# A change to a kernel

A Trainium2 kernel in raw Bass. Each change is traced through the code before it is run; then its result is given, and at the end why.

## The inputs

From the reference program:

~~~python
D_MODEL = 1024
BATCH = 1
SEQ = 1024
DEPTH = 1
GDN_HEADS = 8
GDN_HEAD_DIM = 128
GDN_WIDTH = GDN_HEADS * GDN_HEAD_DIM
SHORT_CONV = 4
CHUNK = 64
CONF_CH = D_MODEL
CONF_KERNEL = 31
N_EXPERTS = 64
TOP_K = 8
N_GROUPS = 8
TOPK_GROUPS = 4
EXPERT_FF = 256
SHARED_FF = 256
ROUTED_SCALE = 2.5
EXPERT_BLOCK = 128
DEEPNORM_ALPHA = (2 * DEPTH) ** 0.25
DEEPNORM_BETA = (8 * DEPTH) ** -0.25
EPS = 1e-6
N_IN = 4 * GDN_WIDTH + 2 * GDN_HEADS + 2 * CONF_CH + 2 * D_MODEL
kernel_name = "hybrid_gdn_conformer_moe_deepnorm"
_drawn_inputs = setup_inputs
def setup_inputs(seed: int = 0) -> dict:
    key = jax.random.key(seed)
    ks = jax.random.split(key, 26)
    L, D = DEPTH, D_MODEL
    f32 = jnp.float32
    def nrm(k, shape, scale):
        return jax.random.normal(k, shape, f32) * scale
    dt = jnp.exp(jax.random.uniform(ks[4], (L, GDN_HEADS), f32, jnp.log(1e-3), jnp.log(1e-1)))
    return {
        "x": nrm(ks[0], (BATCH, SEQ, D), 1.0),
        "w_in": nrm(ks[1], (L, D, N_IN), D ** -0.5),
        "conv_qkv": nrm(ks[2], (L, SHORT_CONV, 3 * GDN_WIDTH), SHORT_CONV ** -0.5),
        "a_log": jnp.log(jax.random.uniform(ks[3], (L, GDN_HEADS), f32, 1.0, 16.0)),
        "dt_bias": dt + jnp.log(-jnp.expm1(-dt)),
        "o_norm_g": 1.0 + nrm(ks[5], (L, GDN_HEAD_DIM), 0.02),
        "w_oa": nrm(ks[6], (L, GDN_WIDTH, D), GDN_WIDTH ** -0.5 * DEEPNORM_BETA),
        "dw_w": nrm(ks[7], (L, CONF_KERNEL, CONF_CH), CONF_KERNEL ** -0.5),
        "dw_b": nrm(ks[8], (L, CONF_CH), 0.02),
        "cln_g": 1.0 + nrm(ks[9], (L, CONF_CH), 0.02),
        "cln_b": nrm(ks[10], (L, CONF_CH), 0.02),
        "w_ob": nrm(ks[11], (L, CONF_CH, D), CONF_CH ** -0.5 * DEEPNORM_BETA),
        "w_o": nrm(ks[12], (L, D, D), D ** -0.5 * DEEPNORM_BETA),
        "ln1_g": 1.0 + nrm(ks[13], (L, D), 0.02),
        "ln1_b": nrm(ks[14], (L, D), 0.02),
        "w_router": nrm(ks[15], (L, D, N_EXPERTS), D ** -0.5),
        "router_bias": nrm(ks[16], (L, N_EXPERTS), 0.01),
        "w_gate_e": nrm(ks[17], (L, N_EXPERTS, D, EXPERT_FF), D ** -0.5),
        "w_up_e": nrm(ks[18], (L, N_EXPERTS, D, EXPERT_FF), D ** -0.5),
        "w_down_e": nrm(ks[19], (L, N_EXPERTS, EXPERT_FF, D), EXPERT_FF ** -0.5 * DEEPNORM_BETA),
        "w_sh_gate": nrm(ks[20], (L, D, SHARED_FF), D ** -0.5),
        "w_sh_up": nrm(ks[21], (L, D, SHARED_FF), D ** -0.5),
        "w_sh_down": nrm(ks[22], (L, SHARED_FF, D), SHARED_FF ** -0.5 * DEEPNORM_BETA),
        "ln2_g": 1.0 + nrm(ks[23], (L, D), 0.02),
        "ln2_b": nrm(ks[24], (L, D), 0.02),
    }
def setup_inputs(seed=0):
    import zlib
    import numpy as np
    out = dict(_drawn_inputs(seed))
    spreads = {}
    factors = {'o_norm_g': 4.456,
     'dw_b': 3.043,
     'cln_g': 4.027,
     'cln_b': 5.512,
     'ln2_g': 2.907,
     'ln2_b': 2.848}
    for name, (base, spread) in spreads.items():
        noise = np.random.default_rng([zlib.crc32(name.encode()), seed]).standard_normal(out[name].shape)
        drawn = base * np.exp(spread * noise) if base else spread * noise
        out[name] = __import__('jax').numpy.asarray(drawn.astype(out[name].dtype))
    for name, factor in factors.items():
        out[name] = (out[name] * factor).astype(out[name].dtype)
    return out
~~~

## The kernel

This version passes the check below. Parts that the changes do not touch are left out, as marked.

~~~python
from contextlib import ExitStack
import concourse.bass as bass
from concourse import mybir
F32 = mybir.dt.float32
F32R = mybir.dt.float32r
I32 = mybir.dt.int32
U32 = mybir.dt.uint32
ALU = mybir.AluOpType
ACT = mybir.ActivationFunctionType
AX = mybir.AxisListType
P = 128
S = 1024
# ... lines 13 to 15 left out
HALF = 512
H = 8
GH = 2
NG = H // GH
NPAIR = NT // 2
TAPS_S, TAPS_L = 4, 31
# ... lines 22 to 40 left out
def alone(eng, passed):
    eng.sem_inc(passed, 1)
class Kernel:
# ... lines 44 to 46 left out
    def sems(self, ctx, *names):
        out = [self.nc.alloc_semaphore(n) for n in names]
        self.stage_sems += out
        return out[0] if len(out) == 1 else out
# ... lines 51 to 55 left out
    def sb(self, ctx, name, shape, dt=F32):
        return ctx.enter_context(self.nc.sbuf_tensor(name, shape, dt))
    def ring(self, ctx, tag):
# ... lines 59 to 62 left out
        r["loaded"] = [self.sems(ctx, f"{tag}_loaded{j}") for j in range(2)]
        r["raw_free"], r["hi_ready"], r["w_ready"], r["w_free"] = self.sems(
# ... lines 65 to 79 left out
    def constants(self):
        nc, ctx, a = self.nc, self.ctx, self.a
        self.passed = nc.alloc_semaphore("passed")
        sb = self.sb
# ... lines 84 to 88 left out
        self.neg_mask = sb(ctx, "neg_mask", [P, P])
        self.lvl_mask = sb(ctx, "lvl_mask", [P, LEVELS, P])
        self.par = sb(ctx, "par", [P, KT, N_PAR])
        self.ong = sb(ctx, "ong", [P, 1])
        self.gcol_neg = sb(ctx, "gcol_neg", [P, NT, H])
        self.bcol = sb(ctx, "bcol", [P, NT, H])
        self.nbecol = sb(ctx, "nbecol", [P, NT, H])
        self.kdcol = sb(ctx, "kdcol", [P, NT, H])
        self.gc_d = nc.dram_tensor("gc_rows", (H, S), F32, kind="Internal").ap()
        self.be_d = nc.dram_tensor("beta_rows", (H, S), F32, kind="Internal").ap()
        self.o_d = nc.dram_tensor("o_rows", (D, S), F32, kind="Internal").ap()
# ... lines 100 to 106 stand in the diff
    def load_x(self):
        nc, a = self.nc, self.a
        with ExitStack() as ctx:
            sb = self.sb
            xtok = sb(ctx, "xtok", [P, NT, D])
            rows = sb(ctx, "par_rows", [N_PAR, D])
            junk = sb(ctx, "fill", [P, HALF, 2])
            wab = sb(ctx, "wab", [P, KT, P])
            wab_hi = sb(ctx, "wab_hi", [P, KT, P], F32R)
            wab_lo = sb(ctx, "wab_lo", [P, KT, P], F32R)
            dtb = sb(ctx, "dtb", [H, 1])
# ... lines 118 to 127 left out
            x_in = [self.sems(ctx, f"x_in{i}") for i in range(NT)]
            (par_in, wab_in, small_in, c_ready, xt_done, hi_done, lo_done, par_done, par_used,
             ab_hi, ab_lo, ab_done, fill_ready, out_done, dv, av, cols_done, beta_moved, gcol_done, gl_done) = self.sems(
# ... lines 131 to 136 left out
            def _(sp):
# ... lines 138 to 147 left out
                sp.dma_start(self.ong[:], a["o_norm_g"].rearrange("a n -> n a")).then_inc(small_in, 16)
# ... lines 149 to 160 left out
            def _(pool):
                g = nc.gpsimd
                chain = [0]
                def link(ins):
                    chain[0] += 1
                    ins.then_inc(c_ready, 1)
# ... lines 167 to 309 left out
    def w_in_tile(self, col):
        return self.a["w_in"][0, :, bass.ds(col, P)].rearrange("(k p) n -> p k n", p=P)
    def glu(self):
        nc = self.nc
        PAD = TAPS_L - 1
        with ExitStack() as ctx:
# ... lines 316 to 319 left out
            pj_done, pj_free, a_moved, b_sig, u_done, u_free, stored = self.sems(
# ... lines 321 to 323 left out
            def _(sp):
                sp.sem_inc(r["raw_free"], 2)
                with sp.Fori(0, KT) as c:
# ... lines 327 to 329 left out
            def _(pe):
                pe.sem_inc(r["w_free"], 2)
                pe.sem_inc(pj_free, 2)
                with pe.Fori(0, KT) as c:
# ... lines 334 to 340 left out
            def _(act):
# ... lines 342 to 363 left out
                with act.Fori(0, KT // 2 - 1) as c2:
# ... lines 365 to 369 left out
            def _(dve):
# ... lines 371 to 383 left out
                with dve.Fori(0, KT // 2 - 1) as c2:
# ... lines 385 to 389 left out
            def _(pool):
                pool.sem_inc(u_free, 2)
                with pool.Fori(0, KT // 2) as c2:
                    for b in range(2):
                        c = c2 * 2 + b
                        pool.wait_ge(u_done, c + 2)
                        alone(pool, self.passed)
                        pool.dma_start(self.u_d[bass.ds(c * P, P), :], u[b][:]).then_inc(stored, 16)
                        pool.wait_ge(stored, c * 16 + 16)
                        pool.sem_inc(u_free, 1)
    def delta_net(self):
# ... lines 401 to 408 stand in the diff
            zt = sq
            nxt = sb(ctx, "qkv_next", [P, 3, GH, S])
            cur = sb(ctx, "qkv_cur", [P, 3, GH, S])
# ... lines 412 to 418 stand in the diff
            atl = [sb(ctx, f"a_lvl{l}", [P, 4, P]) for l in range(NA)]
            xt, xx, yy = (sb(ctx, n, [P, 4, P]) for n in ("inv_t", "inv", "y_sb"))
            kbe, kd, vb = (sb(ctx, n, [P, 4, P]) for n in ("k_beta_e", "k_dec", "v_beta"))
            wt = xx
            st = sb(ctx, "state", [P, GH, P])
            ob, osq = (sb(ctx, n, [P, 4 * P]) for n in ("o_pair", "o_sq"))
            orn = osq
            vn = osq[:, 0:GH * P].rearrange("p (h t) -> p h t", h=GH)
            z_d = nc.dram_tensor("z_rows", (D, S), F32, kind="Internal").ap()
            pj = [ctx.enter_context(nc.psum_tensor(f"dn_pj{j}", [P, 2, HALF], F32)) for j in range(2)]
            ga, gb, gc, gd = (ctx.enter_context(nc.psum_tensor(f"dn_{n}", [P, 4, P], F32)) for n in "abcd")
            pj_done, pj_moved, conv_sem, silu_done, sq_done, ns_done, rn_done, n_scaled, z_ready, z_stored, cur_ready = \
                self.sems(ctx, "dn_pj_done", "dn_pj_moved", "dn_conv", "dn_silu", "dn_sq", "dn_ns_done", "dn_rn",
                          "dn_scaled", "dn_z_ready", "dn_z_stored", "dn_cur_ready")
            (slices_in, z_in, egc_done, kb_ready, qk_done, ld_ready, dt_done, at_ready, masked, kvt_done, kv_read,
             xt_t, xt_evac, x_upd, y_done, y_evac, z_done, w_done, w_evac, vn_done, vn_evac, o_done, o_read,
             ds_done, s_upd, osq_done, ss_done, orn_done, o_fin, o_stored, ld_sub, act_ln, zero_s) = self.sems(
                ctx, "slices_in", "zs_in", "egc_done", "kb_ready", "qk_done", "ld_ready", "dt_done", "at_ready",
# ... lines 437 to 443 stand in the diff
            KIND = (3, 0, 1, 2)
            CONV_TILE = 1 + 2 * TAPS_S
            FLAT = "p a b -> p (a b)"
            def after(eng, sem, value):
# ... lines 448 to 460 stand in the diff
                return G * 6 + 2 * (p - 1) + j
            @block.sync
            def _(sp):
                def tile(G, p, j):
                    after(sp, r["w_ready"], G * 8 + 2 * p + j - 1)
                    sp.dma_start(r["raw"][j][:], self.w_in_tile(KIND[p] * D + G * GH * P + j * P)
# ... lines 467 to 473 stand in the diff
                        sp.dma_start(dst[:], src[bass.ds(g * GH, GH), 2 * p * P:2 * (p + 1) * P]
                                     .partition_broadcast(P)).then_inc(slices_in, 16)
                def z_slice(g, p):
                    q = g * 4 + p
                    sp.wait_ge(o_fin, 1 + q)
                    sp.wait_ge(z_stored, g * 32 + 32)
# ... lines 480 to 491 stand in the diff
                                tile(g + 1, p + 1, j)
# ... lines 493 to 499 stand in the diff
                        tile(0, p, j)
                for j in range(2):
                    tile(1, 0, j)
                all_pairs(sp, solve)
            @block.tensor
            def _(pe):
                mm, tr = nc.tensor.matmul, nc.tensor.transpose
                def fill(G, p, s):
                    j, k = s // KT, s % KT
                    n = G * 8 + 2 * p + j
                    if k == 0:
                        pe.wait_ge(r["w_ready"], n + 1)
                        after(pe, pj_moved, n - 1)
# ... lines 513 to 515 left out
                def norm_sum(G, p, m):
                    pe.wait_ge(sq_done, G * 4 + 2 * (p - 1) + m // 2 + 1)
                    after(pe, rn_done, G * 8 + 4 * (p - 1) + m)
                    mm(gd[:].rearrange(FLAT), self.ones[:],
                       sq[m // 2][:, (m % 2) * HALF:(m % 2 + 1) * HALF], start=True, stop=True
                       ).then_inc(ns_done, 1)
                def solve(g, p, more, prev):
                    q = g * 4 + p
                    G = g + 1
                    steps = iter(range(2 * KT))
                    def f(n=1):
                        for _ in range(n if more else 0):
                            fill(G, p, next(steps))
                    def square_sum(q, bank):
                        pe.wait_ge(osq_done, q + 1)
                        mm(bank[:].rearrange(FLAT), self.ones[:], osq[:], start=True, stop=True).then_inc(ss_done, 1)
# ... lines 532 to 538 stand in the diff
                        last = mm(gb[:, u, :], cur[:, K, hh, tok(p, cc)], cur[:, Q, hh, tok(p, cc)], start=True, stop=True)
                    last.then_inc(qk_done, 1)
                    f()
                    pe.wait_ge(o_read, 1 + q)
                    pe.wait_ge(s_upd, 1 + 2 * q)
                    for u, (hh, cc) in enumerate(units):
                        tr(gc[:, u, :], cur[:, K, hh, tok(p, cc)], self.ident[:])
                    if p == 0:
                        pe.wait_ge(silu_done, g * 6 + 6)
                    for u, (hh, cc) in enumerate(units):
                        last = tr(gd[:, u, :], cur[:, V, hh, tok(p, cc)], self.ident[:])
                    last.then_inc(kvt_done, 1)
# ... lines 551 to 559 left out
                    for l in range(1, LEVELS):
                        if l == 1:
                            pe.wait_ge(xt_evac, q * 6 + 1)
                            pe.wait_ge(masked, 1 + q * 7 + 2)
                        else:
                            pe.wait_ge(x_upd, q * 7 + l)
                            pe.wait_ge(masked, 1 + q * 7 + l + 1)
# ... lines 567 to 573 left out
                        if more and p in (2, 3) and l <= 4:
                            if l == 1:
                                pe.wait_ge(act_ln, 1 + q)
# ... lines 577 to 593 left out
                    if prev:
                        pe.wait_ge(act_ln, 1 + q)
                    for cc in range(2):
                        s = q * 2 + cc
                        pe.wait_ge(s_upd, 1 + s)
                        if p == 0 and cc == 0:
                            pe.wait_ge(zero_s, g + 1)
                        for hh in range(GH):
# ... lines 602 to 606 left out
                        for hh in range(GH):
                            u = 2 * hh + cc
                            last = mm(gd[:, u, :], kd[:, u, :], vn[:, hh, :], start=True, stop=True)
                        for hh in range(GH):
                            u = 2 * hh + cc
                            mm(gc[:, u, :], st[:, hh, :], qd[:, hh, cc * P:(cc + 1) * P], start=True, stop=False)
                            last = mm(gc[:, u, :], vn[:, hh, :], qk[:, u, :], start=False, stop=True)
                        last.then_inc(o_done, 1)
                    if p == NPAIR - 1 and not more:
                        square_sum(q, ga)
                for p in range(NPAIR):
# ... lines 618 to 622 left out
                all_pairs(pe, solve)
            @block.scalar
            def _(act):
# ... lines 626 to 631 left out
                def tile_move(G, p, j):
# ... lines 633 to 635 left out
                    if p == 0:
                        after(act, n_scaled, G * 8)
                        A(zt[j][:], ps, ACT.Silu).then_inc(pj_moved, 1)
                    else:
                        after(act, conv_sem, conv_no(G, p, j) * (2 * TAPS_S) - 2 * TAPS_S)
                        A(rp[j][:, PAD:PAD + S], ps, ACT.Copy).then_inc(pj_moved, 1)
                    hi(G * 4 + p + 1, j, n + 1)
                def tile_silu(G, p, j):
# ... lines 644 to 647 left out
                    if p == 3:
                        act.wait_ge(kvt_done, 1 + G * 4)
# ... lines 650 to 657 left out
                        A(sq[j][:], nxt[:, KIND[p], j, :], ACT.Square).then_inc(sq_done, 1)
                def norm(G, p, m):
                    i = G * 8 + 4 * (p - 1) + m
                    act.wait_ge(ns_done, i + 1)
                    A(sq[m // 2][:, m % 2 * HALF:(m % 2 + 1) * HALF], gd[:].rearrange(FLAT), ACT.Ln, bias=self.eps[:]
                      ).then_inc(rn_done, 1)
                def norm_exp(G, p):
                    act.wait_ge(rn_done, G * 8 + 4 * p)
                    for j in range(2):
                        A(sq[j][:], sq[j][:], ACT.Exp, scale=-0.5).then_inc(rn_exp, 1)
                def squares(q):
# ... lines 669 to 674 stand in the diff
                    act.wait_ge(act_ln, 1 + q + 1)
                    A(orn[:], orn[:], ACT.Exp, scale=-0.5).then_inc(orn_done, 1)
                def cur_k(g):
                    act.wait_ge(n_scaled, g * 8 + 8)
                    act.wait_ge(kvt_done, 1 + g * 4)
                    A(cur[:, K], nxt[:, K], ACT.Copy).then_inc(cur_ready, 1)
# ... lines 681 to 686 stand in the diff
                    A(egc[:].rearrange(FLAT), gcb[:].rearrange(FLAT), ACT.Exp).then_inc(egc_done, 1)
                    act.wait_ge(ld_ready, 1 + q + 1)
                    A(dt[:].rearrange(FLAT), ld[:].rearrange(FLAT), ACT.Exp).then_inc(dt_done, 1)
                    if prev:
                        if p == 0:
                            tile_silu(g, 3, 1)
                        squares(q - 1)
                        if more and p > 0:
                            tile_silu(G, p - 1, 0)
                            tile_move(G, p - 1, 1)
# ... lines 697 to 702 stand in the diff
                        A(yy[:].rearrange(FLAT), ga[:].rearrange(FLAT), ACT.Copy).then_inc(y_evac, 1)
                        if l > 1:
                            A(xt[:].rearrange(FLAT), gc[:].rearrange(FLAT), ACT.Copy).then_inc(xt_evac, 1)
# ... lines 706 to 711 stand in the diff
                        if more and l == 4:
                            tile_move(G, p, 0)
                        if more and l == 6 and p == 3:
                            cur_k(G)
                    act.wait_ge(w_done, q + 1)
                    A(wt[:].rearrange(FLAT), ga[:].rearrange(FLAT), ACT.Copy).then_inc(w_evac, 1)
                    if more and p == 3:
                        tile_move(G, p, 1)
                    for cc in range(2):
                        act.wait_ge(vn_done, q * 2 + cc + 1)
                        A(vn, gb[:].rearrange("p (h c) t -> p h c t", c=2)[:, :, cc, :], ACT.Copy).then_inc(vn_evac, 1)
                        if more and p == 3 and cc == 0:
                            tile_silu(G, p, 0)
                    if p == NPAIR - 1 and not more:
# ... lines 726 to 730 left out
                for p in range(NPAIR):
# ... lines 732 to 740 left out
                all_pairs(act, solve)
            @block.vector
            def _(dve):
                v = nc.vector
                tt, stt = v.tensor_tensor, v.scalar_tensor_tensor
# ... lines 746 to 748 left out
                def conv(G, p, j, part=range(-1, TAPS_S)):
# ... lines 750 to 755 left out
                    if 0 in part:
                        dve.wait_ge(pj_moved, n + 1)
                        if p == 1 and j == 0:
                            after(dve, cur_ready, G * 2)
                        if p == 3:
                            after(dve, silu_done, G * 6)
                    for t in part:
                        if t < 0:
                            continue
                        w = self.par[:, bass.ds(G * GH + j, 1), R_SC + t * 3 + KIND[p]]
                        for hf in range(2):
                            acc = nxt[:, KIND[p], j, hf * HALF:(hf + 1) * HALF]
                            src = rp[j][:, hf * HALF + t:hf * HALF + t + HALF]
                            if t == 0:
                                ins = v.tensor_scalar(acc, src, w, None, ALU.mult)
                            else:
                                dve.wait_ge(conv_sem, base + 2 * t + hf - 1)
                                ins = stt(out=acc, in0=src, scalar=w, in1=acc, op0=ALU.mult, op1=ALU.add)
                            ins.then_inc(conv_sem, 1)
# ... lines 775 to 779 left out
                def k_beta(q, g, p):
# ... lines 781 to 783 left out
                    after(dve, qk_done, q)
                    tt(kb[:], cur[:, K, :, 2 * p * P:2 * (p + 1) * P], beb[:], ALU.mult).then_inc(kb_ready, 1)
                def cur_q(g):
                    dve.wait_ge(n_scaled, g * 8 + 8)
                    dve.wait_ge(kvt_done, 1 + g * 4)
                    v.tensor_scalar(cur[:, Q], nxt[:, Q], float(P) ** -0.5, None, ALU.mult).then_inc(cur_ready, 1)
                def finish(q):
                    dve.wait_ge(orn_done, q + 1)
                    dve.wait_ge(z_in, q * 16 + 16)
                    stt(out=ob[:], in0=ob[:], scalar=self.ong[:], in1=orn[:], op0=ALU.mult, op1=ALU.mult).then_inc(self.o_self, 1)
                    dve.wait_ge(self.o_self, q + 1)
                    tt(ob[:], ob[:], zs[:].rearrange(FLAT), ALU.mult).then_inc(o_fin, 1)
                def solve(g, p, more, prev):
                    q = g * 4 + p
                    G = g + 1
                    tap_numbers = iter(range(TAPS_L))
                    if more:
                        tap_plan = ((7, 3, 6, 2, 1, 7), (7, 3, 6, 2, 1, 7), (8, 4, 7, 1, 0, 6), (8, 4, 7, 1, 0, 9))[p]
                    else:
                        tap_plan = (5, 4, 5, 5, 5, 2)
                    def taps(n):
# ... lines 805 to 818 stand in the diff
                        dve.wait_ge(o_done, 1 + g * 8)
                        v.memset(st[:], 0.0).then_inc(zero_s, 1)
                    if not prev:
                        k_beta(q, g, p)
                    dve.wait_ge(egc_done, 1 + q + 1)
                    tt(qd[:], cur[:, Q, :, 2 * p * P:2 * (p + 1) * P], egc[:], ALU.mult)
                    taps(2)
                    dve.wait_ge(kvt_done, 1 + q + 1)
                    def col(x):
                        return x[:, 2 * p:2 * p + 2, bass.ds(g * GH, GH)].rearrange("p c h -> p h c")\
                            .unsqueeze(3).to_broadcast([P, GH, 2, P])
                    v4 = lambda x: x[:].rearrange("p (h c) t -> p h c t", c=2)
                    dve.wait_ge(o_done, 1 + 2 * q)
# ... lines 832 to 835 left out
                    dve.wait_ge(qk_done, q + 1)
                    dve.wait_ge(masked, 1 + q * 7)
                    tt(at[:], ga[:], dt[:], ALU.mult).then_inc(at_ready, 1)
                    tt(qk[:], gb[:], dt[:], ALU.mult).then_inc(self.qk_sem, 1)
                    dve.wait_ge(masked, 1 + q * 7 + 1)
# ... lines 841 to 843 left out
                    for l in range(1, LEVELS):
# ... lines 845 to 859 left out
                        if l == 5 and p < NPAIR - 1:
                            k_beta(q + 1, g, p + 1)
                        if l == 6 and p == NPAIR - 1 and more:
                            cur_q(G)
                            k_beta(q + 1, G, 0)
                    for cc in range(2):
                        dve.wait_ge(o_done, 1 + q * 2 + cc + 1)
                        for hh in range(GH):
                            ins = stt(out=st[:, hh, :], in0=st[:, hh, :],
                                      scalar=egc[:, hh, (cc + 1) * P - 1:(cc + 1) * P], in1=gd[:, 2 * hh + cc, :],
                                      op0=ALU.mult, op1=ALU.add)
                        ins.then_inc(s_upd, 1)
                        if cc == 0 and more and p == 3:
                            conv(G, p, 1, range(-1, 2))
                        elif cc == 0:
                            taps(3)
                            dve.wait_ge(s_upd, 1 + q * 2 + 1)
                    dve.wait_ge(o_stored, 16 + q * 16)
                    v.tensor_copy(ob[:], gc[:].rearrange(FLAT)).then_inc(o_read, 1)
                    if more and p == 3:
                        conv(G, p, 1, range(2, TAPS_S))
                    if p == NPAIR - 1 and not more:
# ... lines 882 to 884 left out
                for p in range(NPAIR):
# ... lines 886 to 891 left out
                all_pairs(dve, solve)
            @block.gpsimd
            def _(pool):
                tt = nc.gpsimd.tensor_tensor
                def z_store(G):
                    for j in range(2):
                        pool.wait_ge(pj_moved, G * 8 + j + 1)
                        alone(pool, self.passed)
                        pool.dma_start(z_d[bass.ds(G * GH * P + j * P, P), :], zt[j][:]).then_inc(z_stored, 16)
                def o_store(g, p):
                    pool.wait_ge(o_fin, 1 + g * 4 + p + 1)
                    alone(pool, self.passed)
                    pool.dma_start(self.o_d[bass.ds(g * GH * P, GH * P), 2 * p * P:2 * (p + 1) * P]
                                   .rearrange("(h p) t -> p h t", p=P),
                                   ob[:].rearrange("p (h t) -> p h t", h=GH)).then_inc(o_stored, 16)
                def solve(g, p, more, prev):
                    q = g * 4 + p
                    pool.wait_ge(slices_in, q * 32 + 32)
                    pool.wait_ge(self.qk_sem, 1 + q)
                    v4 = lambda x: x[:].rearrange("p (h c) t -> p h c t", c=2)
                    tt(v4(ld), gcb[:].rearrange("p h (c t) -> p h c t", c=2),
                       self.gcol_neg[:, 2 * p:2 * p + 2, bass.ds(g * GH, GH)].rearrange("p c h -> p h c")
                       .unsqueeze(3).to_broadcast([P, GH, 2, P]), ALU.add).then_inc(ld_sub, 1)
                    pool.wait_ge(ld_sub, q + 1)
                    tt(ld[:], ld[:], self.neg_mask[:].unsqueeze(1).to_broadcast([P, 4, P]), ALU.add).then_inc(ld_ready, 1)
                    if more and p == 1:
                        z_store(g + 1)
                    pool.wait_ge(at_ready, q + 1)
                    for l in range(LEVELS):
                        if l == NA:
                            pool.wait_ge(x_upd, q * 7 + 1)
                        elif l > NA:
                            pool.wait_ge(y_done, q * 6 + l - NA)
                        tt(atl[l % NA][:], at[:], self.lvl_mask[:, l, :].unsqueeze(1).to_broadcast([P, 4, P]),
                           ALU.mult).then_inc(masked, 1)
                    if prev:
                        o_store(*((g, p - 1) if p else (g - 1, NPAIR - 1)))
# ... lines 929 to 943 stand in the diff
            r = self.ring(ctx, "br")
            src_hi = [sb(ctx, f"br_src_hi{b}", [P, KT, HALF], F32R) for b in range(2)]
            src_lo = [sb(ctx, f"br_src_lo{b}", [P, KT, HALF], F32R) for b in range(2)]
            oh = [sb(ctx, f"o_in{i}", [P, HALF]) for i in range(2)]
            sg = [sb(ctx, f"br_sig{b}", [P, HALF]) for b in range(2)]
            ht = [sb(ctx, f"br_h{b}", [P, HALF]) for b in range(2)]
            rstd = sb(ctx, "cln_rstd", [P, HALF])
            ps = [ctx.enter_context(nc.psum_tensor(f"br_ps{i}", [P, HALF], F32)) for i in range(4)]
            st_m = [ctx.enter_context(nc.psum_tensor(f"cln_sum{t}", [P, HALF], F32)) for t in range(2)]
            st_v = [ctx.enter_context(nc.psum_tensor(f"cln_var{t}", [P, HALF], F32)) for t in range(2)]
            o_in = [self.sems(ctx, f"o_in_sem{i}") for i in range(2)]
            uc_in = [self.sems(ctx, f"uc_in{t}") for t in range(2)]
            uc = sb(ctx, "uc", [P, KT, S])
            (o_hi, o_lo, mean_done, centred, sqd, var_done, sqrt_done, rstd_done, normed, activated, u_hi, u_lo,
             mm_done, sig_done, ps_read, h_ready, h_stored) = self.sems(
# ... lines 959 to 965 left out
            def _(sp):
                def tile(t, c, br, j):
                    w = (a["w_oa"], a["w_ob"])[br][0, :, bass.ds(c * P, P)].rearrange("(k p) n -> p k n", p=P)
                    sp.dma_start(r["raw"][j][:], w if j == 0 else self.w_in_tile(c * P + (COL_GA, COL_GB)[br])
                                 ).then_inc(r["loaded"][j], 16)
                for t in range(2):
                    sp.dma_start(uc[:, :, hs[t]], self.uc_d[:, hs[t]].rearrange("(k p) t -> p k t", p=P)
                                 ).then_inc(uc_in[t], 16)
                for t in range(2):
# ... lines 975 to 987 left out
                    with sp.Fori(1, KT) as c:
# ... lines 989 to 993 left out
            def _(pe):
                mm = nc.tensor.matmul
                for t in range(2):
                    pe.wait_ge(uc_in[t], 16)
                    for k in range(KT):
                        last = mm(st_m[t][:], self.ones[:], uc[:, k, hs[t]], start=k == 0, stop=k == KT - 1)
# ... lines 1000 to 1005 left out
                for t in range(2):
                    pe.wait_ge(o_lo, (t + 1) * KT)
                    with pe.Fori(0, KT) as c:
# ... lines 1009 to 1022 left out
            def _(act):
# ... lines 1024 to 1036 left out
                def u_split(t):
                    for k in range(KT):
                        act.wait_ge(activated, t * KT + k + 1)
                        A(src_hi[1][:, k, :], uc[:, k, hs[t]], ACT.Copy).then_inc(u_hi, 1)
                def squares(t):
                    for k in range(KT):
# ... lines 1043 to 1046 left out
                        A(self.cln_sq[k % 2][:], uc[:, k, hs[t]], ACT.Square).then_inc(sqd, 1)
                def activate(t):
# ... lines 1049 to 1052 left out
                    for k in range(KT):
                        act.wait_ge(normed, t * KT + k + 1)
                        A(uc[:, k, hs[t]], uc[:, k, hs[t]], ACT.Silu, scale=self.par[:, k, R_CG:R_CG + 1],
                          bias=self.par[:, k, R_CB:R_CB + 1]).then_inc(activated, 1)
                for t in range(2):
# ... lines 1058 to 1079 left out
                    with act.Fori(0, KT - 1) as c:
# ... lines 1081 to 1083 left out
            def _(dve):
# ... lines 1085 to 1090 left out
                def centre(t):
                    dve.wait_ge(mean_done, t + 1)
                    for k in range(KT):
                        v.scalar_tensor_tensor(out=uc[:, k, hs[t]], in0=st_m[t][:], scalar=-1.0 / D,
                                               in1=uc[:, k, hs[t]], op0=ALU.mult, op1=ALU.add).then_inc(centred, 1)
# ... lines 1096 to 1100 left out
                def u_split(t):
                    for k in range(KT):
                        dve.wait_ge(u_hi, t * KT + k + 1)
                        tt(src_lo[1][:, k, :], uc[:, k, hs[t]], src_hi[1][:, k, :].bitcast(F32), ALU.subtract
                           ).then_inc(u_lo, 1)
                def normalize(t):
# ... lines 1107 to 1110 left out
                    for k in range(KT):
                        tt(uc[:, k, hs[t]], uc[:, k, hs[t]], rstd[:], ALU.mult).then_inc(normed, 1)
                for t in range(2):
# ... lines 1114 to 1137 left out
                    with dve.Fori(0, KT - 1) as c:
# ... lines 1139 to 1141 left out
            def _(pool):
                pool.dma_start(self.credit_d[0], self.ong[:]).then_inc(h_stored, 16)
                for t in range(2):
                    with pool.Fori(0, KT) as c:
                        pool.wait_ge(h_ready, c + t * KT + 1)
                        pool.dma_start(self.h_d[bass.ds(c * P, P), hs[t]], ht[0][:]).then_inc(h_stored, 16)
                pool.wait_ge(h_stored, 16 + 2 * KT * 16)
    def norm_stats(self, dve, y, stats, mv, sem, base, met=None):
        v = self.nc.vector
        for hf in range(2):
            v.bn_stats(stats[:, hf, :], y[:, hf * HALF:(hf + 1) * HALF]).then_inc(sem, 1)
        dve.wait_ge(sem, base + 2)
        if met is not None:
            alone(dve, met)
        v.bn_aggr(mv[:], stats[:]).then_inc(sem, 1)
    def mix_norm(self):
        nc, sb, a = self.nc, self.sb, self.a
        with ExitStack() as ctx:
# ... lines 1160 to 1176 left out
            w_in = [self.sems(ctx, f"wo_in{i}") for i in range(PARTS)]
            h_in = [self.sems(ctx, f"h_in{j}") for j in range(2)]
            xr_in = [self.sems(ctx, f"xres_in{j}") for j in range(2)]
            x1_out = [self.sems(ctx, f"x1_out{j}") for j in range(2)]
            (w_hi, w_lo, h_hi, h_lo, par_in, mm_done, res, st, sq, rstd, nrm, x1_ready, tr_done, th, tl, z_done, z_out) = \
                self.sems(ctx, "wo_hi_s", "wo_lo_s", "h_hi_s", "h_lo_s", "ln1_par", "mix_mm", "ln1_res", "ln1_st",
# ... lines 1183 to 1186 left out
            def _(sp):
                def h_tile(i, j):
                    sp.dma_start(hraw[j][:], self.h_d[:, bass.ds(i * P, P)].rearrange("(k p) t -> p k t", p=P)
                                 ).then_inc(h_in[j], 16)
                def x_tile(i, j):
                    sp.dma_start(y[j][:], a["x"][0, bass.ds(i * P, P), :]).then_inc(xr_in[j], 16)
# ... lines 1193 to 1203 left out
                with sp.Fori(1, NT // 2) as i2:
# ... lines 1205 to 1211 left out
            def _(pool):
# ... lines 1213 to 1216 left out
                with pool.Fori(0, NT // 2) as i2:
                    for j in range(2):
# ... lines 1219 to 1222 left out
                        pool.dma_start(self.x1_d[bass.ds(i * P, P), :], y[j][:]).then_inc(x1_out[j], 16)
# ... lines 1224 to 1227 left out
            def _(pe):
# ... lines 1229 to 1248 left out
                with pe.Fori(1, NT // 2) as i2:
# ... lines 1250 to 1254 left out
            def _(act):
# ... lines 1256 to 1261 left out
                def tile(i, j, more):
# ... lines 1263 to 1267 left out
                    A(self.x1_hi[:, :, bass.ds(i * P, P)].rearrange("p (b k) t -> p b k t", b=2), tp[j][:],
# ... lines 1269 to 1274 left out
                with act.Fori(0, NT // 2 - 1) as i2:
# ... lines 1276 to 1280 left out
            def _(dve):
# ... lines 1282 to 1285 left out
                def finish(i, j):
                    dve.wait_ge(th, i + 1)
                    for b in range(2):
                        last = v.tensor_tensor(self.x1_lo[:, 4 * b:4 * b + 4, bass.ds(i * P, P)], tp[j][:, b],
                                               self.x1_hi[:, 4 * b:4 * b + 4, bass.ds(i * P, P)].bitcast(F32),
# ... lines 1291 to 1318 left out
                with dve.Fori(0, NT // 2 - 1) as i2:
# ... lines 1320 to 1323 left out
    def shared_and_route(self):
        nc, sb, a = self.nc, self.sb, self.a
        with ExitStack() as ctx:
# ... lines 1327 to 1367 left out
            w_in = [self.sems(ctx, f"sh_in{j}") for j in range(2)]
            y_in = [self.sems(ctx, f"shx_in{j}") for j in range(2)]
            (wr_in, b_in, wd_in, wr_hi, wr_lo, wr_z, r_mm, r_sig, r_tr, dv, pos_done, cnt_done, fill_in, w_hi, w_lo, mm_s,
             act_s, hid_s, hh_s, hl_s, wdh_s, wdl_s, mm_d, y_add, y_out, pool_c, scat, sl_ready, cut) = self.sems(
# ... lines 1372 to 1375 left out
            self.sel_done = self.sems(ctx, "sel_done")
# ... lines 1377 to 1474 left out
            def _(dve):
# ... lines 1476 to 1478 left out
                def step(ins):
                    n[0] += 1
                    ins.then_inc(dv, 1)
# ... lines 1482 to 1576 left out
            def _(pool):
# ... lines 1578 to 1591 left out
                for i in range(NT * 8):
                    pool.indirect_dma_start(self.slot_d, bass.IndirectOffsetOnAxis(si8[:, i:i + 1], 0),
                                            pair[:, i, :], None).then_inc(scat, 16)
                pool.wait_ge(scat, NT * 8 * 16)
    def block_tables(self):
        nc, sb = self.nc, self.sb
        Q = E * NT // P
        with ExitStack() as ctx:
            rows = sb(ctx, "slot_rows", [P, Q, P, 2])
            ps = ctx.enter_context(nc.psum_tensor("tab_ps", [P, 2, Q, P], F32))
            r_in, tr_done, tab = self.sems(ctx, "rows_in", "tab_tr", "tab_done")
# ... lines 1603 to 1625 left out
    def experts(self):
        nc, sb, a = self.nc, self.sb, self.a
        with ExitStack() as ctx:
# ... lines 1629 to 1649 left out
            w_in = [self.sems(ctx, f"e_in{q}_gate", f"e_in{q}_up") for q in range(SLOTS)]
            d_in = self.sems(ctx, *(f"e_in{q}_down" for q in range(SLOTS)))
            (hi_s, lo_s, xg_in, t_done, xh_s, xl_s, gu_done, sg_s, hid_s, ht_done, hh_s, hl_s, y_done, y_ready,
             idx_c, idx_t, scat, init) = self.sems(
# ... lines 1654 to 1663 left out
            def plan(eng, e):
                row = self.plan[0:1, bass.ds(e, 1), :]
                nb = eng.value_load(row[:, :, 0:1].rearrange("p a b -> p (a b)"), min_val=1, max_val=NT)
                base = eng.value_load(row[:, :, 1:2].rearrange("p a b -> p (a b)"), min_val=0, max_val=E * NT)
                return nb, base
            def all_experts(eng, expert):
                with eng.Fori(0, E // BUFS - 1) as e3:
# ... lines 1671 to 1680 left out
            def _(sp):
                def load(e, j):
                    for i in range(PIECES):
# ... lines 1684 to 1686 left out
                        if i < 4:
                            for n, w in enumerate((a["w_gate_e"], a["w_up_e"])):
                                sp.dma_start(r[:, :, n, :],
                                             w[0, bass.ds(e, 1)].rearrange("o (p k) f -> p (o k) f", k=KT)
                                             [:, 2 * i:2 * i + 2, :]).then_inc(w_in[q][n], 16)
                        else:
                            sp.dma_start(r, a["w_down_e"][0, bass.ds(e, 1)].rearrange("o (c p) n -> p (o c) n", p=P)
# ... lines 1694 to 1696 left out
                with sp.Fori(1, E // BUFS) as e3:
# ... lines 1698 to 1702 left out
            def _(pool):
# ... lines 1704 to 1707 left out
                def gather():
                    alone(pool, self.passed)
                    pool.indirect_dma_start(xg[:], None, self.x1_d, bass.IndirectOffsetOnAxis(idx_g[:, 0:1], 0)
                                            ).then_inc(xg_in, 16)
                def scatter():
                    alone(pool, self.passed)
                    pool.indirect_dma_start(self.y_d, bass.IndirectOffsetOnAxis(idx_s[:, 0:1], 0), yb[:], None,
# ... lines 1715 to 1743 left out
                with pool.Fori(0, E) as e:
                    nb, base = plan(pool, e)
                    with pool.Fori(0, nb) as b:
                        n = base + b
                        row_numbers(n, self.tok_tab[:, bass.ds(e * NT + b, 1)])
# ... lines 1749 to 1762 left out
            def _(pe):
# ... lines 1764 to 1807 left out
                def expert(e, j, nth, more):
                    nb, base = plan(pe, e)
                    blk(e, j, base, True)
                    with pe.If(nb > 1):
                        with pe.Fori(1, nb) as b:
# ... lines 1813 to 1817 left out
            def _(act):
                A = nc.scalar.activation
                def hi(j, nth, i):
                    q, r, h, _ = piece(j, i)
                    for sem in w_in[q] if i < 4 else (d_in[q],):
                        act.wait_ge(sem, loads_before(j, i, nth))
# ... lines 1824 to 1826 left out
                def blk(e, b, gb, split):
# ... lines 1828 to 1844 left out
                    A(yb[:], fl(yp[:]), ACT.Copy, scale=self.wt_tab[:, bass.ds(e * NT + b, 1)]).then_inc(y_ready, 1)
                    split(4, 5)
                def expert(e, j, nth, more):
# ... lines 1848 to 1852 left out
                    with act.If(nb > 1):
                        with act.Fori(1, nb) as b:
# ... lines 1855 to 1865 left out
            def _(dve):
# ... lines 1867 to 1891 left out
                def expert(e, j, nth, more):
# ... lines 1893 to 1897 left out
                    with dve.If(nb > 1):
                        with dve.Fori(1, nb) as b:
# ... lines 1900 to 1907 left out
    def final_norm(self):
        nc, sb, a = self.nc, self.sb, self.a
        with ExitStack() as ctx:
# ... lines 1911 to 1916 left out
            y_in = [self.sems(ctx, f"y2_in{i}") for i in range(NT)]
            par_in, st, sq, rc, nrm, fin, out = self.sems(ctx, "ln2_par", "ln2_st", "ln2_sq", "ln2_rc", "ln2_nrm",
# ... lines 1919 to 1963 left out
    ctx = ExitStack()
    with ctx:
        k = Kernel(nc, a)
        k.ctx = ctx
# ... lines 1968 to 2007 left out
def kernel(**inputs):
# ... lines 2009 to 2013 left out
    for name in _INS:
        arr = np.ascontiguousarray(inputs[name])
        arrays[f"in_{name}_dram"] = arr
        args.append(nc.dram_tensor(f"in_{name}_dram", arr.shape, mybir.dt.from_np(arr.dtype),
                                   kind="ExternalInput").ap())
    args.append(nc.dram_tensor("out_0_dram", (1, S, D), F32, kind="ExternalOutput").ap())
# ... lines 2020 to 2022 left out
~~~

## The check

Each version is built for the chip and then run in the instruction-level simulator with its race detector on. The run must end, and the outputs must be finite and agree with the reference within bounds. A version can fail by a data race, a semaphore race, a deadlock, NaN or inf, wrong values, a read of memory that it has not written, or a refusal by the build. The simulator fills memory that was never written with NaN and refuses most reads of bytes that still belong to an earlier tile.

## Change 1, to the kernel above

~~~diff
--- before.py
+++ after.py
@@ -100,7 +100,7 @@
         self.h_d = nc.dram_tensor("h_rows", (D, S), F32, kind="Internal").ap()
         self.x1_d = nc.dram_tensor("x1_table", (NROW, D), F32, kind="Internal").ap()
         self.y_d = nc.dram_tensor("y_acc", (NROW, D), F32, kind="Internal").ap()
-        self.credit_d = nc.dram_tensor("credit", (2, P, 1), F32, kind="Internal").ap()
+        self.credit_d = nc.dram_tensor("credit", (3, P, 1), F32, kind="Internal").ap()
         self.u_d = nc.dram_tensor("glu_rows", (D, TAPS_L - 1 + S), F32, kind="Internal").ap()
         self.uc_d = nc.dram_tensor("conv_rows", (D, S), F32, kind="Internal").ap()
         self.slot_d = nc.dram_tensor("slot_pairs", (E * S, 2), F32, kind="Internal").ap()
@@ -401,8 +401,8 @@
         nc, sb, a = self.nc, self.sb, self.a
         PAD = TAPS_S - 1
         with ExitStack() as ctx:
-            u_in = sb(ctx, "u_in", [P, TAPS_L - 1 + HALF])
-            uc = sb(ctx, "uc_half", [P, HALF])
+            u_in = [sb(ctx, f"u_in{j}", [P, TAPS_L - 1 + HALF]) for j in range(2)]
+            uc = [sb(ctx, f"uc_half{j}", [P, HALF]) for j in range(2)]
             r = self.ring(ctx, "dn")
             rp = [sb(ctx, f"pre_conv{j}", [P, PAD + S]) for j in range(2)]
             sq = [sb(ctx, f"norm_sq{j}", [P, S]) for j in range(2)]
@@ -412,7 +412,8 @@
             gcb = sb(ctx, "gc_bc", [P, GH, 2 * P])
             beb = sb(ctx, "beta_bc", [P, GH, 2 * P])
             zs = sb(ctx, "z_pair", [P, GH, 2 * P])
-            egc, qd, kb = (sb(ctx, n, [P, GH, 2 * P]) for n in ("exp_gc", "q_decayed", "k_beta"))
+            egc, qd = (sb(ctx, n, [P, GH, 2 * P]) for n in ("exp_gc", "q_decayed"))
+            kb = beb
             ld, at, qk = (sb(ctx, n, [P, 4, P]) for n in ("decay", "a_t", "qk_t"))
             dt = ld
             NA = 3
@@ -437,7 +438,9 @@
                 "masked", "kvt_done", "kv_read", "xt_t", "xt_evac", "x_upd", "y_done", "y_evac", "z_done",
                 "w_done", "w_evac", "vn_done", "vn_evac", "o_done", "o_read", "ds_done", "s_upd", "osq_done",
                 "ss_done", "orn_done", "o_fin", "o_stored", "ld_sub", "act_ln", "zero_s")
-            u_loaded, taps_done, uc_stored = self.sems(ctx, "u_loaded", "taps_done", "uc_stored")
+            taps_done = self.sems(ctx, "taps_done")
+            u_loaded = [self.sems(ctx, f"u_loaded{j}") for j in range(2)]
+            uc_stored = [self.sems(ctx, f"uc_stored{j}") for j in range(2)]
             rn_exp, self.qk_sem, self.o_self = self.sems(ctx, "rn_exp", "qk_ready", "o_self")
             block = ctx.enter_context(nc.Block())
             Q, K, V = range(3)
@@ -448,13 +451,9 @@
                 if not isinstance(value, int) or value > 0:
                     eng.wait_ge(sem, value)
             def all_pairs(eng, solve):
-                for p in range(NPAIR):
-                    solve(0, p, True, p > 0)
-                with eng.Fori(1, NG - 1) as g:
+                for g in range(NG):
                     for p in range(NPAIR):
-                        solve(g, p, True, True)
-                for p in range(NPAIR):
-                    solve(NG - 1, p, False, True)
+                        solve(g, p, g < NG - 1, g + p > 0)
             def tok(p, cc):
                 return slice((2 * p + cc) * P, (2 * p + cc + 1) * P)
             def conv_no(G, p, j):
@@ -467,7 +466,7 @@
                                  ).then_inc(r["loaded"][j], 16)
                 def slices(g, p):
                     q = g * 4 + p
-                    sp.wait_ge(kb_ready, 1 + q)
+                    after(sp, qk_done, q)
                     sp.wait_ge(egc_done, 1 + q)
                     sp.wait_ge(ld_ready, 1 + q)
                     for dst, src in ((gcb, self.gc_d), (beb, self.be_d)):
@@ -480,12 +479,12 @@
                     sp.dma_start(zs[:], z_d[bass.ds(g * GH * P, GH * P), 2 * p * P:2 * (p + 1) * P]
                                  .rearrange("(h p) t -> p h t", p=P)).then_inc(z_in, 16)
                 def u_half(g, p):
-                    sp.wait_ge(taps_done, 1 + (g * 4 + p) * TAPS_L)
-                    sp.dma_start(u_in[:], self.u_d[bass.ds(g * 2 * P + p // 2 * P, P),
-                                                   p % 2 * HALF:p % 2 * HALF + TAPS_L - 1 + HALF]).then_inc(u_loaded, 16)
+                    after(sp, taps_done, 1 + (g * 4 + p - 1) * TAPS_L)
+                    sp.dma_start(u_in[p % 2][:], self.u_d[bass.ds(g * 2 * P + p // 2 * P, P),
+                                                   p % 2 * HALF:p % 2 * HALF + TAPS_L - 1 + HALF]).then_inc(u_loaded[p % 2], 16)
                 def solve(g, p, more, prev):
+                    u_half(g, p)
                     slices(g, p)
-                    u_half(g, p)
                     if more:
                         for j in range(2):
                             if p < NPAIR - 1:
@@ -493,7 +492,7 @@
                             else:
                                 tile(g + 2, 0, j)
                     z_slice(g, p)
-                for sem in (kb_ready, taps_done, egc_done, ld_ready, o_fin, act_ln, o_read, s_upd, kvt_done, o_done, masked, self.qk_sem):
+                for sem in (taps_done, egc_done, ld_ready, o_fin, act_ln, o_read, s_upd, kvt_done, o_done, masked, self.qk_sem):
                     sp.sem_inc(sem, 1)
                 for p in range(NPAIR):
                     for j in range(2):
@@ -532,7 +531,7 @@
                     units = [(hh, cc) for hh in range(GH) for cc in range(2)]
                     if p == 0:
                         pe.wait_ge(cur_ready, g * 2 + 2)
-                    pe.wait_ge(kb_ready, 1 + q + 1)
+                    pe.wait_ge(kb_ready, q + 1)
                     for u, (hh, cc) in enumerate(units):
                         mm(ga[:, u, :], cur[:, K, hh, tok(p, cc)], kb[:, hh, cc * P:(cc + 1) * P], start=True, stop=True)
                     for u, (hh, cc) in enumerate(units):
@@ -669,6 +668,8 @@
                     act.wait_ge(o_read, 1 + q + 1)
                     act.wait_ge(o_fin, 1 + q)
                     A(osq[:], ob[:], ACT.Square).then_inc(osq_done, 1)
+                def root_tables():
+                    nc.scalar.preload_act_table_set("natural_log_exp_and_others")
                 def inverse_root(q, bank):
                     act.wait_ge(ss_done, q + 1)
                     A(orn[:], bank[:].rearrange(FLAT), ACT.Ln, scale=1.0 / P, bias=self.eps[:]).then_inc(act_ln, 1)
@@ -681,6 +682,7 @@
                 def solve(g, p, more, prev):
                     q = g * 4 + p
                     G = g + 1
+                    root_tables()
                     act.wait_ge(slices_in, q * 32 + 32)
                     act.wait_ge(o_done, 1 + 2 * q)
                     act.wait_ge(s_upd, 1 + 2 * q)
@@ -697,6 +699,8 @@
                     act.wait_ge(xt_t, q * 6 + 1)
                     A(xx[:].rearrange(FLAT), gc[:].rearrange(FLAT), ACT.Copy).then_inc(xt_evac, 1)
                     if prev:
+                        if p == 0 or more:
+                            root_tables()
                         inverse_root(q - 1, gd)
                     for l in range(1, LEVELS):
                         act.wait_ge(y_done, q * 6 + l)
@@ -706,6 +710,8 @@
                         if more and l == 2 and p > 0:
                             tile_silu(G, p - 1, 1)
                         if more and p in (2, 3) and l <= 4:
+                            if l == 2:
+                                root_tables()
                             norm(G, p - 1, l - 1)
                             if l == 4:
                                 norm_exp(G, p - 1)
@@ -805,14 +811,14 @@
                         for t in (next(tap_numbers) for _ in range(n)):
                             w = self.par[:, bass.ds(g * 2 + p // 2, 1), R_DW + t]
                             if t == 0:
-                                dve.wait_ge(u_loaded, q * 16 + 16)
-                                dve.wait_ge(uc_stored, q * 16 + 16)
-                                ins = v.tensor_scalar(uc[:], u_in[:, 0:HALF], w,
+                                dve.wait_ge(u_loaded[p % 2], (g * 2 + p // 2) * 16 + 16)
+                                dve.wait_ge(uc_stored[p % 2], (g * 2 + p // 2) * 16 + 16)
+                                ins = v.tensor_scalar(uc[p % 2][:], u_in[p % 2][:, 0:HALF], w,
                                                       self.par[:, bass.ds(g * 2 + p // 2, 1), R_DWB],
                                                       ALU.mult, ALU.add)
                             else:
                                 dve.wait_ge(taps_done, 1 + q * TAPS_L + t)
-                                ins = stt(out=uc[:], in0=u_in[:, t:t + HALF], scalar=w, in1=uc[:],
+                                ins = stt(out=uc[p % 2][:], in0=u_in[p % 2][:, t:t + HALF], scalar=w, in1=uc[p % 2][:],
                                           op0=ALU.mult, op1=ALU.add)
                             ins.then_inc(taps_done, 1)
                     if p == 0:
@@ -929,15 +935,17 @@
                     pool.wait_ge(taps_done, 1 + q * TAPS_L + TAPS_L)
                     alone(pool, self.passed)
                     pool.dma_start(self.uc_d[bass.ds(g * 2 * P + p // 2 * P, P), p % 2 * HALF:(p % 2 + 1) * HALF],
-                                   uc[:]).then_inc(uc_stored, 16)
+                                   uc[p % 2][:]).then_inc(uc_stored[p % 2], 16)
                     if p == NPAIR - 1 and not more:
                         o_store(g, p)
                 pool.dma_start(self.credit_d[0], self.ong[:]).then_inc(o_stored, 16)
-                pool.dma_start(self.credit_d[1], self.ong[:]).then_inc(uc_stored, 16)
+                for j in range(2):
+                    pool.dma_start(self.credit_d[1 + j], self.ong[:]).then_inc(uc_stored[j], 16)
                 z_store(0)
                 all_pairs(pool, solve)
                 pool.wait_ge(o_stored, 16 + NG * NPAIR * 16)
-                pool.wait_ge(uc_stored, 16 + NG * NPAIR * 16)
+                for j in range(2):
+                    pool.wait_ge(uc_stored[j], 16 + NG * NPAIR // 2 * 16)
     def branches(self):
         nc, sb, a = self.nc, self.sb, self.a
         with ExitStack() as ctx:
~~~

### Trace

1. The diff in order.
- `credit_d` grows from 2 to 3 rows.
- `u_in` [P, 542] and `uc` [P, 512] become pairs of buffers.
- `kb` stops being its own [P, GH, 2P] tile and becomes `beb`.
- `u_loaded` and `uc_stored` become two semaphores each; `taps_done` stays single.
- `all_pairs` is unrolled in Python over g = 0..3.
- `slices` waits `qk_done` >= q in place of `kb_ready` >= 1+q.
- `u_half` waits `1 + (q-1)*31`, fills `u_in[p % 2]`, and moves before `slices`.
- The `kb_ready` credit is dropped, and PE waits `kb_ready` >= q+1.
- ACT gets `root_tables()`, a table preload, at three places.
- The DVE taps use buffer `p % 2` with per-buffer counts.
- Pool stores `uc[p % 2]`, gives two credits and waits for both semaphores at the end.

2. Unrolling. The old calls were (0,p,True,p>0), (1..2,p,True,True) and (3,p,False,True). The new ones are `solve(g, p, g < NG - 1, g + p > 0)`. At g=0, prev = p>0. At g=1,2 both flags are True. At g=3, more=False and prev=True. The flags are identical, and g is always an int, as it already was at g=0 and g=3. A constant index can now be checked by the build: at g=2, p=3, `tile(g + 2, 0, j)` reads column 3*1024 + 4*256 + j*128 = 4096 + j*128. `w_in` has N_IN = 8208 columns, so this is in bounds, and it is the column that the loop reached before. G for `conv` and `par` is at most 3, giving row 3*2+1 = 7 of 8.

3. Alias `kb = beb`. Who writes and reads these bytes? SP's DMA writes them, `tt(kb[:], cur[:, K, ...], beb[:], ALU.mult)` reads and overwrites them, and PE reads them in the `ga` matmuls. Input and output have exactly the same pattern, so each element is read before its own result lands. Two-input `tensor_tensor` has no mode that splits one tensor over both ports (the Trainium skill, VectorE perf modes, gives it 1x and 2x_1P only), so no half runs ahead. Both operands are in SBUF fp32 and the shape is unchanged, so the operands are legal.

4. Reload over `kb`. Can the DMA of pair q land while PE still reads `kb` of q-1? `after(sp, qk_done, q)` needs q increments. The increment sits on the last `gb` matmul of each pair, which follows the four `ga` matmuls. The skill's TensorE page says that matmuls start and complete in program order, so `qk_done` = q means that pair q-1's reads of `kb` ended. PE had waited for `kb_ready` of q-1, so DVE's read of `beb` is covered too. At q=0 there is no wait and no earlier user in this stage. At q=1 SP waits 1, and at q=15 it waits 15. `qk_done` is not in the credit list, so the count is exact.

5. The removed wait. `kb_ready` >= 1+q (with credit) stood for k_beta(q-1) being done, which `qk_done` >= q implies. The `gcb` readers keep `egc_done` and `ld_ready`. The credit disappears from SP's list, and PE's threshold falls by one to q+1: 1 at q=0, 16 at q=15. Could k_beta(q+1) raise the count early and meet PE's wait for q? It waits `qk_done` >= q+1 and follows k_beta(q), so no. Lines 781 to 783, where `k_beta` presumably waits for `slices_in`, are not printed. The old `beb` read needed the same wait, and its count q*32+32 is unchanged.

6. Cycle through this alias? DVE in solve(q) at l=5 calls k_beta(q+1), needing slices(q+1). SP needs `qk_done` >= q+1, which PE produces early in solve(q) from kb of q, already made in solve(q-1), or at the top for q=0. `egc_done` and `ld_ready` of q also come early. Before that, SP passes z_slice(q), which waits `o_fin` for q-1 and `z_stored`; this order is as before. At a group change, k_beta(q+1, G, 0) follows `cur_q(G)` at l=6, still long after `qk_done`. No new edge points backwards.

7. `u_half` is now ahead of `slices`. Can it hold up slices(q+1)? At q+1 it waits 1+q*31, the credit plus the taps of pairs 0..q-1. DVE finished those in solve(q-1), so k_beta(q+1) inside solve(q) is not starved. At q=0 the value is -30 and `after` skips it. At q=1 it is 1, given by SP's own earlier `sem_inc`. At q=2 it is 32: the credit and pair 0's 31 taps, the last users of `u_in[0]`. At q=15 it is 1+14*31 = 435, pairs 0..13, the last user of `u_in[1]` being 13. At most one load per buffer is outstanding.

8. Could the wait for 1 at q=1 be a semaphore race, since DVE may have incremented already? SP's own credit precedes it in program order and meets it alone, and that wait protects nothing, as `u_in[1]` is unused. It gives no ambiguous ordering.

9. Counts per buffer. `u_loaded[p % 2]` is awaited at (2g + p//2)*16+16: q=0 gives 16 on buffer 0, q=1 gives 16 on buffer 1, q=2 gives 32 on buffer 0, q=15 gives 128 on buffer 1, its eighth load. Each value needs every load so far on that semaphore, and the next load waits for the taps that consumed the present one. A partial count from two DMAs therefore cannot fill it.

10. `uc_stored[j]` starts with a 16 credit. q=0 needs 16, q=2 needs 32 (credit plus the store of 0), and q=15 needs 128 (credit plus seven stores). The DMA that reads `uc[j]` is complete before tap 0 overwrites it. Two DMAs in flight on one semaphore, the credit and pair j's store? That store follows 31 taps, of which tap 0 waited for the credit. The final wait is 16 + 16//2*16 = 144 = credit + 8 stores, exact. The credit rows 1 and 2 fit (3, P, 1).

11. Tap 0 of q no longer implies, through the store, that tap 30 of q-1 ended. They touch different `uc` and `u_in` buffers. Tap 1 waits 1+q*31+1, which needs every earlier increment including tap 30 of q-1. DVE is strict FIFO, and Pool's 1+q*31+31 is reached only by pair q's last tap, as tap 0 of q+1 is later in that queue. This is the newly loosened place, and the counts hold it.

12. `root_tables()`. It touches no buffer or semaphore. The named set holds both exp and ln per the skill. A Silu follows some preloads (`tile_silu(g, 3, 1)`), and a function missing from the active set would give garbage; the skill says that the back end inserts a load before each activation that needs one. The later preloads stand before `inverse_root` and `norm`. Whether `preload_act_table_set` takes this name is not printed; a refusal is the residual risk.

13. Space: +2168 B (`u_in`) +2048 (`uc`) -2048 (`kb`) = +2168 B per partition. The total cannot be formed. Semaphores in the stage grow by 2: `u_loaded` and `uc_stored` go from one to two each. Partition extents remain 128.

14. Weighing. No fault was found on the printed lines. The riskiest new access is SP's `beb` load over the bytes that PE reads as `kb`, closed by `after(sp, qk_done, q)`. The remaining doubt is the builder's view of the preload call and the unseen SBUF total. The version is expected to pass.

Verdict before the run: it passes the check (chance of passing: 85 in 100).

### Result

The version passed the check. It also gave the right result on a Trainium2 chip.

## Why change 1 passed

A near version failed with a data race:

~~~text
RaceCondition: Single-core race (core 0)
WRITE(credit) without proper synchronization with prior op WRITE(credit) that updates uc_stored0 to 16, but this WRITE only waited on uc_stored0 >= 0. Both are SDMA packets (numbered per (queue, engine) ring, over the whole run, in the order their producers registered them): prior is packets on SWDGE queue 0 (qPoolDynamic) engines 0,1,2,3,4,5,6,7,8,9,10,11,12,13,14,15 (#9 on engine 0); current is packets on SWDGE queue 0 (qPoolDynamic) engines 0,1,2,3,4,5,6,7,8,9,10,11,12,13,14,15 (#10 on engine 0): same ring (engine 0), but no packet from #9 up to (not including) #10 carries DMB or WB, and a  [cut]
[cut]
~~~

From that version to this one:

~~~diff
--- before.py
+++ after.py
@@ -101,5 +101,5 @@
         self.x1_d = nc.dram_tensor("x1_table", (NROW, D), F32, kind="Internal").ap()
         self.y_d = nc.dram_tensor("y_acc", (NROW, D), F32, kind="Internal").ap()
-        self.credit_d = nc.dram_tensor("credit", (2, P, 1), F32, kind="Internal").ap()
+        self.credit_d = nc.dram_tensor("credit", (3, P, 1), F32, kind="Internal").ap()
         self.u_d = nc.dram_tensor("glu_rows", (D, TAPS_L - 1 + S), F32, kind="Internal").ap()
         self.uc_d = nc.dram_tensor("conv_rows", (D, S), F32, kind="Internal").ap()
@@ -452,11 +452,7 @@
                     eng.wait_ge(sem, value)
             def all_pairs(eng, solve):
-                for p in range(NPAIR):
-                    solve(0, p, True, p > 0)
-                with eng.Fori(1, NG - 1) as g:
+                for g in range(NG):
                     for p in range(NPAIR):
-                        solve(g, p, True, True)
-                for p in range(NPAIR):
-                    solve(NG - 1, p, False, True)
+                        solve(g, p, g < NG - 1, g + p > 0)
             def tok(p, cc):
                 return slice((2 * p + cc) * P, (2 * p + cc + 1) * P)
@@ -945,5 +941,5 @@
                 pool.dma_start(self.credit_d[0], self.ong[:]).then_inc(o_stored, 16)
                 for j in range(2):
-                    pool.dma_start(self.credit_d[1], self.ong[:]).then_inc(uc_stored[j], 16)
+                    pool.dma_start(self.credit_d[1 + j], self.ong[:]).then_inc(uc_stored[j], 16)
                 z_store(0)
                 all_pairs(pool, solve)
~~~

The two credit DMAs on Pool are the place where this could most easily have broken. They are issued back to back with no wait between them, each with its own semaphore. `self.credit_d[1 + j]` sends them to rows 1 and 2, `(3, P, 1)` makes room for row 2, and row 0 belongs to the `o_stored` credit. The three writes therefore touch disjoint bytes and need no order.

In the near version both iterations wrote `self.credit_d[1]`. The message names the pair: a WRITE(credit) that updates `uc_stored0`, and a second one that waited only for `uc_stored0 >= 0`. Both were on one Pool queue and ring. The DMA skill page states the rule: DMAs through the same engine or queue are not ordered, and only a wait on the first one's completion semaphore orders them. Both writes carried `self.ong`, and no printed line reads `credit_d`, so wrong data on a chip is unlikely (not run).

The aliased `kb = beb` holds because `after(sp, qk_done, q)` delays the reload until the last `gb` matmul of pair q-1. That matmul follows the `ga` reads of `kb` in TensorE order. The split `uc` holds because tap 0 waits for 16, 32, up to 128 on its own `uc_stored[p % 2]`, which covers the credit and every earlier store from that buffer.

The trace in hindsight. The forecast was right. Steps 4, 9 and 10 decided it: the `qk_done` count, the per-buffer load and store counts, and the final 144. Step 10 asked only whether rows 1 and 2 fit `(3, P, 1)`. It never asked whether the two unordered credit writes overlap, which is where the near version broke. The pass settles for the build the doubts of steps 12 and 13: the preload call was accepted and the SBUF total fits. Step 5 rested partly on the unprinted wait inside `k_beta`.

To carry over. When one semaphore and its dummy credit DMA are split into several, check that each credit DMA writes its own bytes or waits for the previous one, because issue on one queue does not order their writes.
